# A change to a kernel

A Trainium2 kernel in raw Bass. Each change is traced through the code before it is run; then its result is given, and at the end why.

## The inputs

From the reference program:

~~~python
D_MODEL = 1024
BATCH = 1
SEQ = 256
DEPTH = 2
N_A = DEPTH // 2
N_B = DEPTH - N_A
GLA_HEADS = 4
GLA_QK = D_MODEL // 2
GLA_V = D_MODEL
GLA_HEAD_K = GLA_QK // GLA_HEADS
GLA_HEAD_V = GLA_V // GLA_HEADS
GATE_RANK = 16
GATE_TAU = 16.0
GLA_CHUNK = 64
GLA_IN = 2 * GLA_QK + 2 * GLA_V + GATE_RANK
SB_HEADS = 16
SB_HEAD_DIM = D_MODEL // SB_HEADS
BLOCK_Q = 128
D_FF = 4 * D_MODEL
DEEPNORM_ALPHA = (2.0 * DEPTH) ** 0.25
DEEPNORM_BETA = (8.0 * DEPTH) ** -0.25
LN_EPS = 1e-5
RMS_EPS = 1e-6
HEAD_DIM = 64
N_FOX_HEADS = D_MODEL // (2 * HEAD_DIM)
N_RET_HEADS = D_MODEL // (2 * HEAD_DIM)
FOX_WIDTH = N_FOX_HEADS * HEAD_DIM
RET_WIDTH = N_RET_HEADS * HEAD_DIM
MIX_WIDTH = FOX_WIDTH + RET_WIDTH
D_FF_2 = -(-8 * D_MODEL // (3 * 128)) * 128
CONV_WIDTH = 3
PLE_DIM = 256
Q_BLOCK = 128
RET_CHUNK = 128
ROPE_BASE = 10000.0
NORM_EPS = 1e-6
GN_EPS = 1e-5
IN_SIZES = (FOX_WIDTH, FOX_WIDTH, FOX_WIDTH, N_FOX_HEADS, RET_WIDTH, RET_WIDTH, RET_WIDTH, RET_WIDTH)
def setup_inputs(seed=0):
    out = dict(first_inputs(seed))
    for name, value in second_inputs(seed + 1).items():
        if name != "x":
            out[name + "_2"] = value
    return out
def setup_inputs(seed=0):
    import zlib
    import numpy as np
    out = dict(_drawn_inputs(seed))
    spreads = {}
    factors = {'gla_b_a': 4.48,
     'gla_norm_g': 8.0,
     'forget_bias_2': 25.52,
     'conv_b_2': 8.0,
     'ple_norm_w_2': 5.037}
    for name, (base, spread) in spreads.items():
        noise = np.random.default_rng([zlib.crc32(name.encode()), seed]).standard_normal(out[name].shape)
        drawn = base * np.exp(spread * noise) if base else spread * noise
        out[name] = __import__('jax').numpy.asarray(drawn.astype(out[name].dtype))
    for name, factor in factors.items():
        out[name] = (out[name] * factor).astype(out[name].dtype)
    return out
~~~

## The kernel

This version passes the check below. Parts that the changes do not touch are left out, as marked.

~~~python
import concourse.bass as bass
from concourse import mybir
from contextlib import ExitStack
import numpy as np
S = 256
D = 1024
NT = D // 128
FF = 4096
FF2 = 2816
DEPTH = 2
CW = 2048
N_UP = FF // 256
N_FF = FF2 // 256
FT = FF2 // 128
ALPHA = (2.0 * DEPTH) ** 0.25
LN_EPS, RMS_EPS = 1e-5, 1e-6
GN_EPS = LN_EPS
GLA_H, SB_H, FOX_H, RET_H = 4, 16, 8, 8
GLA_SCALE = 128 ** -0.5
C_GLA_IN = 0
C_GLA_O = C_GLA_IN + 12
C_MLP = [C_GLA_O + 4, 0]
# ... lines 23 to 27 left out
C_IN = [C_B2 + PER_B2 * n for n in range(DEPTH)]
C_OUT = [c + 14 for c in C_IN]
C_FFN = [c + 18 for c in C_IN]
# ... lines 31 to 33 left out
RAW, SPLIT = 6, 3
AHEAD = 2
FREE = dict(gla_in=0, mlp0=12, sb_in=12 + N_UP, mlp1=24 + N_UP, in0=24 + 2 * N_UP, in1=38 + 2 * N_UP)
ZERO = dict(mlp0=0, mlp1=1, ffn0=2, ffn1=3)
H_OF = {1: 0, 2: 4, 3: 8, 5: 12, 7: 16, 11: 18}
# ... lines 39 to 43 left out
def build_program(nc, xT, wstream, wa1, wa2, wf, fbias, pT, params, consts, decay, out):
# ... lines 45 to 47 left out
    with ctx:
        def sb(name, shape, dt=f32):
            return ctx.enter_context(nc.sbuf_tensor(name, shape, dt))
        def sem(name):
            return ctx.enter_context(nc.semaphore(name))
        raw = sb("raw", [128, RAW, CW])
        whi = sb("whi", [128, SPLIT, CW], f32r)
        wlo = sb("wlo", [128, SPLIT, CW], f32r)
        hT = sb("hT", [128, NT, S])
        xhi = sb("xhi", [128, NT, S], f32r)
        xlo = sb("xlo", [128, NT, S], f32r)
        y = sb("y", [128, NT, S])
        sq = sb("sq", [128, NT, S])
        qT = sb("qT", [128, NT, S])
        kT = sb("kT", [128, NT, S])
        v = sb("v", [128, 2, D])
        gT = sb("gT", [128, NT, S])
# ... lines 65 to 79 left out
        def par(name, i):
            return pv[:, PV[name] + i:PV[name] + i + 1]
        ident, blk, tri, neg, perm = (const(n, 128) for n in ("ident", "blk", "tri", "neg", "perm"))
        ones = const("ones", 128)
# ... lines 84 to 87 left out
        yf, sqf, qf, kf, gf = (flat(t) for t in (y, sq, qT, kT, gT))
        rs = misc[:, 2048:3072]
        rs1 = misc[:, 2048:2304]
        dec = misc[:, 0:2048].rearrange("p (h s) -> p h s", h=RET_H)
        def wide(ap, n):
            return ap.unsqueeze(1).to_broadcast([ap.shape[0], n, ap.shape[1]])
        def pair(t, j):
            return t[:, 2 * j:2 * j + 2, :]
        def two(ap):
            return ap.rearrange("p (t s) -> p t s", t=2)
        acc = ctx.enter_context(nc.psum_tensor("acc", [128, NT, S], f32))
        ring = ctx.enter_context(nc.psum_tensor("ring", [128, 4, 512], f32))
        def bank(i):
            return ring[:, i, :]
        def acc_bank(i):
            return acc[:, 2 * i:2 * i + 2, :].rearrange("p t s -> p (t s)")
        def in_bank(j):
            return j if j < 4 else j % 2
        raw_in = [sem(f"raw_in{i}") for i in range(RAW)]
        hi_made, lo_made = sem("hi_made"), sem("lo_made")
        chunk_used = sem("chunk_used")
        gemm_free = sem("gemm_free")
        const_in, x_in, par_in, dec_in, p_in = (sem(n) for n in ("const_in", "x_in", "par_in", "dec_in", "p_in"))
        out_made, out_in = sem("out_made"), sem("out_in")
        acc_zero, acc_done, out_done = sem("acc_zero"), sem("acc_done"), sem("out_done")
        xh_made, x_made, h_made = sem("xh_made"), sem("x_made"), sem("h_made")
        y_made, mean_done, yc_made = sem("y_made"), sem("mean_done"), sem("yc_made")
        sq_made, var_done, rs_made = (sem(n) for n in ("sq_made", "var_done", "rs_made"))
        hid_sq, hid_hi, hid_lo = sem("hid_sq"), sem("hid_hi"), sem("hid_lo")
        a_copied, conv_step, conv_made, gelu_made = (sem(n) for n in ("a_copied", "conv_step", "conv_made", "gelu_made"))
# ... lines 118 to 124 stand in the diff
         g_ud, g_st, g_od, g_sq, g_var, g_rs) = (sem("gla_" + n) for n in (
             "a1_done", "a1_copied", "gate_done", "ln", "cum", "exp", "kend", "dec", "attd", "attc", "attm",
             "ktd", "ktc", "ud", "st", "od", "sq", "var", "rs"))
        s_z, s_ln, s_sp, s_L, s_lw, s_w, s_wm, s_o = (sem("sb_" + n) for n in ("z", "ln", "sp", "L", "lw", "w", "wm", "o"))
        f_log, f_logit, f_ln, f_cum, f_z, f_mx, f_e, f_p, f_td, f_tc, f_o = (
            sem("fox_" + n) for n in ("log", "logit", "lnf", "cum", "z", "mx", "e", "p", "td", "tc", "o"))
        r_rot, r_rdy, r_s, r_m, r_o, r_c, r_mean, r_yc, r_sq, r_var, r_rs = (
            sem("ret_" + n) for n in ("rot", "rdy", "s", "m", "o", "c", "mean", "yc", "sq", "var", "rs"))
        class Own:
            def __init__(self, eng, s):
                self.eng, self.s, self.n = eng, s, 0
            def mark(self, ins):
                self.n += 1
                ins.then_inc(self.s, 1)
# ... lines 139 to 141 left out
            def sync(self, ins):
                self.need(self.mark(ins))
        block = ctx.enter_context(nc.Block())
        @block.sync
        def _(sp):
# ... lines 147 to 149 left out
            with sp.Fori(1, N_CHUNKS // RAW) as m:
                for j in range(RAW):
                    sp.wait_ge(lo_made, m * RAW + (j + 1 - RAW))
                    sp.dma_start(raw[:, j, :], wstream[m * RAW + j]).then_inc(raw_in[j], 16)
            for c in range(N_CHUNKS // RAW * RAW, N_CHUNKS):
                sp.wait_ge(lo_made, c + 1 - RAW)
# ... lines 156 to 160 left out
        def split_hi(act, c, m=0):
            if c >= N_CHUNKS:
                return
            act.wait_ge(raw_in[c % RAW], m * 16 + 16 * (c // RAW + 1))
            if c >= SPLIT:
                act.wait_ge(chunk_used, m * RAW + (c - SPLIT + 1))
            act.copy(whi[:, c % SPLIT, :], raw[:, c % RAW, :]).then_inc(hi_made, 1)
        def split_lo(dve, c, m=0):
            if c >= N_CHUNKS:
                return
            dve.wait_ge(hi_made, m * RAW + (c + 1))
            if c >= SPLIT:
                dve.wait_ge(chunk_used, m * RAW + (c - SPLIT + 1))
            dve.tensor_tensor(wlo[:, c % SPLIT, :], raw[:, c % RAW, :], whi[:, c % SPLIT, :].bitcast(f32),
                              ALU.subtract).then_inc(lo_made, 1)
        @block.tensor
        def _(pe):
            def three(o, l1, l2, r1, r2, start, stop, **kw):
                pe.matmul(o, l1, r1, start=start, stop=False, **kw)
                pe.matmul(o, l1, r2, start=False, stop=False, **kw)
                return pe.matmul(o, l2, r1, start=False, stop=stop, **kw)
            def gemm(c, b, x_need=None, tokens_out=False, m=0):
# ... lines 183 to 185 left out
                if x_need is not None:
                    for k in range(NT):
                        if k % 2 == 0:
                            pe.wait_ge(x_made, 4 * x_need + k // 2 + 1)
                        for t in range(2):
                            w = slice(k * 256 + t * 128, k * 256 + t * 128 + 128)
                            mm = three(outs[t], wh[:, w], wl[:, w], xhi[:, k, :], xlo[:, k, :], k == 0 and t == 0,
                                       k == NT - 1, skip_group_check=True)
                    mm.then_inc(chunk_used, 1)
                    return
                for t in range(2):
                    for k in range(NT):
                        if tokens_out:
                            tok, w = slice(t * 128, t * 128 + 128), slice(k * 256, k * 256 + 256)
                            mm = three(outs[t], xhi[:, k, tok], xlo[:, k, tok], wh[:, w], wl[:, w], k == 0, k == NT - 1)
                        else:
                            w = slice(k * 256 + t * 128, k * 256 + t * 128 + 128)
                            mm = three(outs[t], wh[:, w], wl[:, w], xhi[:, k, :], xlo[:, k, :], k == 0, k == NT - 1)
                mm.then_inc(chunk_used, 1)
            def down(c, s, m=0, last=False):
                pe.wait_ge(lo_made, m * RAW + (c + 1))
                for k in range(2):
                    for t in range(NT):
                        w = slice(k * D + t * 128, k * D + t * 128 + 128)
                        mm = three(acc[:, t, :], whi[:, c % SPLIT, w], wlo[:, c % SPLIT, w], hhi[:, s, k, :],
                                   hlo[:, s, k, :], False, False, skip_group_check=True)
                        if last and k == 1 and t % 2 and t < NT - 1:
                            mm.then_inc(acc_done, 1)
                mm.then_inc(chunk_used, 1)
            def sums(src, made, base, o, done):
                for t in range(NT):
                    if t % 2 == 0:
                        pe.wait_ge(made, base + t // 2 + 1)
                    mm = pe.matmul(o, ones, src[:, t, :], start=(t == 0), stop=(t == NT - 1))
                mm.then_inc(done, 1)
            def layer_norm(n):
# ... lines 222 to 228 stand in the diff
                for j in range(4):
                    pe.wait_ge(y_made, 4 * (6 + 3 * L) + j + 1)
                    for k in range(2):
                        for t in (2 * j, 2 * j + 1):
                            w = slice(k * D + t * 128, k * D + t * 128 + 128)
                            mm = three(acc[:, t, :], whi[:, c % SPLIT, w], wlo[:, c % SPLIT, w], hhi[:, 2, k, :],
                                       hlo[:, 2, k, :], k == 0 and t % 2 == 0, k == 1, skip_group_check=True)
                mm.then_inc(chunk_used, 1)
# ... lines 237 to 242 stand in the diff
                        pe.wait_ge(gemm_free, free + j - 3)
                    gemm(c + j, j % 4, x_need if j == 0 else None, j in tokens)
                    if j in between:
                        between[j]()
                pe.wait_ge(gemm_free, free + n)
            def mlp(n, x_need):
                c0, free, h0 = C_MLP[n], FREE[f"mlp{n}"], N_UP * n
                gemm(c0, 0, x_need)
                pe.wait_ge(acc_zero, ZERO[f"mlp{n}"] + 1)
                with pe.Fori(0, (N_UP - 1) // 3) as m:
                    for i in range(1, 4):
                        cu = c0 + 2 * i - 1
# ... lines 255 to 260 left out
            def ffn(L, x_need):
                c0, b = C_FFN[L], N_FF * L
# ... lines 263 to 280 left out
            def scores(b, l, r):
                pe.matmul(b[:, 0:256], l[:, 0:128], r, start=True, stop=False, skip_group_check=True)
                return pe.matmul(b[:, 256:384], l[:, 128:256], r[:, 128:256], start=False, stop=False,
                                 skip_group_check=True)
            def values(t, h, col, W):
                o = acc[head(h), t, :]
                pe.matmul(o, v[:, 0, col:col + 64], W[:, 0:256], start=True, stop=False, skip_group_check=True)
                return pe.matmul(o[:, 128:256], v[:, 1, col:col + 64], W[:, 256:384], start=False, stop=True,
                                 skip_group_check=True)
            def gate_input():
# ... lines 291 to 293 left out
                for k in range(NT):
                    mm = pe.matmul(acc[0:16, 0, :], wa1_sb[:, k, :], hT[:, k, :], start=(k == 0), stop=(k == NT - 1))
                mm.then_inc(a1_done, 1)
            def gate_logits():
                pe.wait_ge(a1_copied, 1)
                for h in range(GLA_H):
                    mm = pe.matmul(acc[:, 2 + h, :], wa2_sb[:, h * 128:h * 128 + 128], a1_sb,
                                   start=(h % 2 == 0), stop=True, skip_group_check=True)
                mm.then_inc(gate_done, 1)
            wide_product(C_GLA_IN, 12, FREE["gla_in"], 0, range(4, 8), {0: gate_input, 1: gate_logits})
            for h in range(GLA_H):
                pe.wait_ge(g_kend, h + 1)
                for t in range(2):
                    mm = pe.transpose(ring[:, t, h * 128:h * 128 + 128], kT[:, 4 + h, t * 128:t * 128 + 128], ident)
            mm.then_inc(g_ktd, 1)
            pe.wait_ge(g_dec, 1)
            for t in range(2):
                tok = slice(t * 128, t * 128 + 128)
                for h in range(GLA_H):
                    mm = pe.matmul(ring[:, 2 + t, h * 128:h * 128 + 128], kT[:, h, tok], qT[:, h, tok],
                                   start=True, stop=True)
                mm.then_inc(g_attd, 1)
            pe.wait_ge(g_ktc, 1)
            keT = two(yf[:, 0:1024])
            for n in range(3):
                r = slice(64 * (n % 2), 64 * (n % 2) + 64)
                if n:
                    pe.wait_ge(g_st, n)
                for h in range(GLA_H):
                    mm = pe.matmul(ring[:, h // 2, (h % 2) * 256:(h % 2) * 256 + 256],
                                   keT[r, n // 2, h * 128:h * 128 + 128], v[r, n // 2, h * 256:h * 256 + 256],
                                   start=True, stop=True)
                mm.then_inc(g_ud, 1)
# ... lines 327 to 332 stand in the diff
                    for t in range(2):
                        pe.matmul(acc[:, 2 * h + e, t * 128:t * 128 + 128], v[:, t, ec:ec + 128],
                                  attm[:, t, h * 128:h * 128 + 128], start=True, stop=False, skip_group_check=True)
                        for n in (2 * t, 2 * t + 1):
                            if n:
                                sc = (n - 1) * 1024 + ec
                                mm = pe.matmul(acc[:, 2 * h + e, n * 64:n * 64 + 64], misc[:, sc:sc + 128],
# ... lines 340 to 353 stand in the diff
            wide_product(C_SB_IN, 12, FREE["sb_in"], 3, range(4, 8), {})
            for i in range(SB_H + 4):
                if i < SB_H:
                    h = i
                    if h >= 4:
                        pe.wait_ge(s_w, h - 3)
                    scores(bank(h % 4), kT[head(h), h // 2, :], qT[head(h), h // 2, :]).then_inc(s_z, 1)
                if 0 <= i - 2 < SB_H:
                    h = i - 2
                    b, L = bank(h % 4), yf[:, (h % 2) * 384:(h % 2) * 384 + 384]
                    pe.wait_ge(s_L, h + 1)
                    pe.matmul(b[:, 0:256], tri, L[:, 0:256], start=False, stop=False, skip_group_check=True)
                    pe.matmul(b[:, 128:256], neg, L[:, 256:384], start=False, stop=False, skip_group_check=True)
                    pe.matmul(b[:, 256:384], tri, L[:, 256:384], start=False, stop=True,
                              skip_group_check=True).then_inc(s_lw, 1)
                if 0 <= i - 4:
                    h = i - 4
                    pe.wait_ge(s_wm, h + 1)
                    values(h // 2, h, h * 64, sqf[:, (h % 3) * 384:(h % 3) * 384 + 384]).then_inc(s_o, 1)
# ... lines 373 to 376 left out
            for L in range(DEPTH):
                X = 6 + 4 * L
                def norm_and_forget():
# ... lines 380 to 382 left out
                    for k in range(NT):
                        mm = pe.matmul(acc[0:FOX_H, 0, :], wf_sb[:, L, k, :], hT[:, k, :], start=(k == 0),
                                       stop=(k == NT - 1))
                    mm.then_inc(f_log, 1)
                def scale_column():
                    pe.wait_ge(rs_made, 4 + 3 * L + 1)
                    for t in range(2):
                        mm = pe.matmul(acc[:, 4, t:t + 1], rs1[:, t * 128:t * 128 + 128], ident[:, 0:1],
                                       start=(t == 0), stop=True, skip_group_check=True)
                    mm.then_inc(r_col_done, 1)
                def rotate(n):
# ... lines 394 to 398 left out
                    for t in range(4, NT):
                        mm = pe.matmul(acc[:, t, :], perm, (kT if n else qT)[:, t, :], start=(t % 2 == 0),
                                       stop=True, skip_group_check=True)
                    mm.then_inc(r_rot, 1)
                def fox_step(i):
                    done = FOX_H * L
                    if i < FOX_H:
# ... lines 406 to 414 left out
                        pe.matmul(b[:, 0:128], ones[0:FOX_H, :], nc_h[:, 0:128], start=False, stop=False,
                                  skip_group_check=True)
                        pe.matmul(b[:, 128:384], ones[0:FOX_H, :], nc_h, start=False, stop=True,
                                  skip_group_check=True).then_inc(f_z, 1)
# ... lines 419 to 427 left out
                    if 0 <= i - 2:
# ... lines 429 to 432 left out
                        values(h // 2, h, h * 64,
                               sqf[:, 1152 + (h % 2) * 384:1536 + (h % 2) * 384]).then_inc(f_o, 1)
# ... lines 435 to 446 left out
                for i in range(RET_H + 2):
                    if i < RET_H:
# ... lines 449 to 458 left out
                        scores(bank((2 + h) % 4), kT[head(h), t, :], qT[head(h), t, :]).then_inc(r_s, 1)
                    if i >= 2:
                        h = i - 2
                        pe.wait_ge(r_m, RET_H * L + h + 1)
                        values(4 + h // 2, h, 512 + h * 64,
                               sqf[:, (h % 3) * 384:(h % 3) * 384 + 384]).then_inc(r_o, 1)
                for j in range(2):
# ... lines 466 to 489 stand in the diff
                    if j == 3:
                        pe.wait_ge(rs_made, 4 + 3 * L + 3)
# ... lines 492 to 498 stand in the diff
            for dst, src in ((pv[:, :], params), (wa1_sb[:, :, :], wa1), (wa2_sb[:, :], wa2), (wf_sb[:, :, :, :], wf),
                             (fb_sb[:, :], fbias)):
                act.dma_start(dst, src).then_inc(par_in, 16)
            act.dma_start(cst[:, :], consts).then_inc(const_in, 16)
            def x_high(X, src, waits):
                for j in range(4):
                    act.wait_ge(*waits(j))
                    act.copy(pair(xhi, j), src(j)).then_inc(xh_made, 1)
            def from_h(X):
                return lambda j: (h_made, H_OF[X] + j + 1)
            def squares(n, src, made, base):
                for j in range(4):
                    act.wait_ge(made, base + j + 1)
                    act.activation(pair(sq, j), pair(src, j), ACT.Square).then_inc(sq_made, 1)
            def power(r, psum, scale, eps):
                own.sync(act.activation(r, psum, ACT.Ln, bias=eps_col[eps], scale=scale))
                return act.activation(r, r, ACT.Exp, scale=-0.5)
            def inverse_root(n, psum, eps):
                act.wait_ge(var_done, n + 1)
                power(rs1, psum, 1 / D, eps).then_inc(rs_made, 1)
# ... lines 519 to 521 left out
            def weighted_high(n, w, i0, j):
                act.wait_ge(y_made, 4 * (4 + n) + j + 1)
                for t in (2 * j, 2 * j + 1):
                    ins = act.activation(xhi[:, t, :], hT[:, t, :], ACT.Copy, scale=par(w, i0 + t))
                ins.then_inc(xh_made, 1)
            def squares_of_h(n):
                squares(4 + n, hT, y_made, 4 * (4 + n))
            def evacuate(c, n, dest, between):
                for j in range(n):
                    split_hi(act, c + j + AHEAD)
                    act.wait_ge(chunk_used, c + j + 1)
# ... lines 533 to 541 left out
            def ahead(c, n):
                for j in range(n):
                    split_hi(act, c + j + AHEAD)
            def mlp(n):
                c0, free, h0 = C_MLP[n], FREE[f"mlp{n}"], N_UP * n
# ... lines 547 to 561 left out
            def ffn(L):
                c0, b = C_FFN[L], N_FF * L
# ... lines 564 to 592 left out
            def a1_copy():
                act.wait_ge(a1_done, 1)
                act.copy(a1_sb, acc[0:16, 0, :]).then_inc(a1_copied, 1)
            def gate_ln():
# ... lines 597 to 603 left out
                act.activation(sqf[:, 0:1024], sqf[:, 0:1024], ACT.Ln, bias=1.0).then_inc(g_ln, 1)
            def gate_exp():
                act.wait_ge(g_cum, 2)
                act.activation(yf[:, 0:1024], yf[:, 0:1024], ACT.Exp, scale=1 / 16).then_inc(g_exp, 1)
                act.activation(sqf[:, 0:1024], yf[:, 1024:2048], ACT.Exp, scale=1 / 16).then_inc(g_exp, 1)
                act.activation(sqf[:, 1024:2048], yf[:, 1024:2048], ACT.Exp, scale=-1 / 16).then_inc(g_exp, 1)
            def gla_dest(j):
                if j < 4:
                    return pair(qT if j < 2 else kT, j % 2), None, None
                if j < 8:
                    return v_part(j - 4), None, None
                return pair(gT, j - 8), ACT.Silu, 1.0
            evacuate(C_GLA_IN, 12, gla_dest, {0: a1_copy, 1: gate_ln, 4: gate_exp})
            load_exp_ln()
            act.wait_ge(g_ktd, 1)
            own.mark(act.copy(yf[:, 0:512], ring[:, 0, :]))
            act.copy(yf[:, 512:1024], ring[:, 1, :]).then_inc(g_ktc, 1)
# ... lines 621 to 634 stand in the diff
            mlp(0)
            ln_part(1)
            x_high(3, lambda j: pair(hT, j), from_h(3))
            def sb_dest(j):
                if j < 4:
                    return pair(kT, j), None, None
                if j < 8:
# ... lines 642 to 644 left out
            for i in range(SB_H + 2):
                if i < SB_H:
                    h = i
                    a, b = gf[:, (h % 2) * 384:(h % 2) * 384 + 384], bank(h % 4)[:, 0:384]
# ... lines 649 to 667 left out
            for L in range(DEPTH):
                X = 6 + 4 * L
# ... lines 670 to 774 left out
        def _(dve):
            own = Own(dve, dve_own)
            def x_low(X, src, js=range(4)):
                for j in js:
                    dve.wait_ge(xh_made, 4 * X + j + 1)
                    dve.tensor_tensor(pair(xlo, j), src(j), pair(xhi, j).bitcast(f32), ALU.subtract).then_inc(x_made, 1)
            def ahead(c, n):
                for j in range(n):
                    split_lo(dve, c + j + AHEAD)
            def zero_acc(s, n):
                dve.wait_ge(s, n)
                dve.memset(acc[:, :, :], 0.0).then_inc(acc_zero, 1)
            def residual(j, psum):
                dve.scalar_tensor_tensor(pair(y, j), pair(hT, j), ALPHA, psum, ALU.mult, ALU.add).then_inc(y_made, 1)
            def layer_norm(n, X):
                dve.wait_ge(y_made, 4 * n + 4)
                dve.wait_ge(mean_done, n + 1)
                for j in range(4):
                    dve.scalar_tensor_tensor(pair(y, j), wide(bank(0)[:, 0:S], 2), -1 / D, pair(y, j), ALU.mult,
                                             ALU.add).then_inc(yc_made, 1)
                dve.wait_ge(yc_made, 4 * n + 4)
                dve.wait_ge(rs_made, n + 1)
                for j in range(4):
                    own.sync(dve.tensor_tensor(pair(y, j), pair(y, j), wide(rs1, 2), ALU.mult))
                    for t in (2 * j, 2 * j + 1):
                        ins = dve.tensor_scalar(hT[:, t, :], y[:, t, :], par("ln_g", 8 * n + t), par("ln_b", 8 * n + t),
                                                ALU.mult, ALU.add)
                    ins.then_inc(y_made if X is None else h_made, 1)
                    for i in ([j - 1] if j else []) + ([3] if j == 3 else []):
                        if X is None:
                            weighted_low(6, "attn_w", 0, [i])
                        else:
                            x_low(X, lambda i: pair(hT, i), [i])
            def weighted_low(X, w, i0, js=range(4)):
                for j in js:
                    dve.wait_ge(xh_made, 4 * X + j + 1)
                    for t in (2 * j, 2 * j + 1):
# ... lines 812 to 817 stand in the diff
                    for t in (2 * j, 2 * j + 1):
                        ins = dve.scalar_tensor_tensor(y[:, t, :], hT[:, t, :], par("fin_w", t), rs1, ALU.mult, ALU.mult)
                    ins.then_inc(out_made, 1)
            def mlp(n):
                c0, free, h0 = C_MLP[n], FREE[f"mlp{n}"], N_UP * n
                def hidden(i, m=0):
                    s = i % 3
                    dve.wait_ge(gemm_free, m * 3 + (free + i + 1))
                    dve.tensor_tensor(pair(kT, s), pair(qT, s), pair(qT, s), ALU.mult).then_inc(hid_sq, 1)
                    dve.wait_ge(hid_sq, m * 3 + (h0 + i + 1))
                    dve.wait_ge(hid_hi, m * 3 + (h0 + i + 1))
                    dve.tensor_tensor(hlo[:, s, :, :], pair(kT, s), hhi[:, s, :, :].bitcast(f32),
                                      ALU.subtract).then_inc(hid_lo, 1)
                split_lo(dve, c0 + AHEAD)
                hidden(0)
                with dve.Fori(0, (N_UP - 1) // 3) as m:
                    for i in range(1, 4):
                        cu = c0 + 2 * i - 1
                        split_lo(dve, cu + AHEAD, m)
# ... lines 837 to 842 stand in the diff
                else:
                    dve.wait_ge(chunk_used, c + 1)
            def ffn(L):
                c0, b = C_FFN[L], N_FF * L
                pads = qf[:, 0:1032].rearrange("p (a s) -> p a s", a=4)[:, :, 0:2]
                own.sync(dve.memset(pads, 0.0))
                def a_part(c, i, m=0):
                    s = i % 2
                    dve.wait_ge(chunk_used, m * RAW + (c + 1))
                    pad = qf[:, s * 516:s * 516 + 516].rearrange("p (t s) -> p t s", t=2)
                    dve.tensor_tensor(pad[:, :, 2:258], two(bank(2 * s)), wide(rs1, 2), ALU.mult).then_inc(a_copied, 1)
                def conv(i, m=0):
                    s = i % 2
                    dve.wait_ge(a_copied, m * 2 + (b + i + 1))
                    for step in range(3):
                        for t in range(2):
# ... lines 859 to 862 left out
                            if step == 0:
                                bias = pv[:, bass.ds(tile + (PV["conv_b"] + L * FT), 1)]
                                ins = dve.tensor_scalar(o, qf[:, at:at + 256], w, bias, ALU.mult, ALU.add)
                            else:
                                ins = dve.scalar_tensor_tensor(o, qf[:, at:at + 256], w, o, ALU.mult, ALU.add)
                        ins.then_inc(conv_step if step < 2 else conv_made, 1)
                        if step < 2:
                            dve.wait_ge(conv_step, m * 4 + (2 * (b + i) + step + 1))
                def gated(c, i, m=0):
# ... lines 872 to 874 left out
                    dve.tensor_tensor(a, a, wide(rs1, 2), ALU.mult).then_inc(gelu_scaled, 1)
                    dve.wait_ge(gelu_scaled, m * 2 + (b + i + 1))
                    dve.wait_ge(chunk_used, m * RAW + (c + 1))
# ... lines 878 to 910 left out
            for L in range(DEPTH):
                w = pv[:, PV["attn_w"] + 8 * L:PV["attn_w"] + 8 * L + 8].unsqueeze(2).to_broadcast([128, NT, FOX_H])
                ins = dve.tensor_tensor(wf_sb[:, L, :, :], wf_sb[:, L, :, :], w, ALU.mult)
# ... lines 914 to 932 left out
            for h in range(GLA_H):
                dve.tensor_tensor(kT[:, 4 + h, :], kT[:, h, :], y[:, h, :], ALU.mult).then_inc(g_kend, 1)
            split_lo(dve, 6 + AHEAD)
            dve.wait_ge(g_exp, 3)
            dve.wait_ge(g_kend, GLA_H)
            own.mark(dve.scalar_tensor_tensor(qf[:, 0:1024], qf[:, 0:1024], GLA_SCALE, sqf[:, 0:1024], ALU.mult, ALU.mult))
            dve.tensor_tensor(kf[:, 0:1024], kf[:, 0:1024], sqf[:, 1024:2048], ALU.mult).then_inc(g_dec, 1)
            for c in range(7, 12):
                split_lo(dve, c + AHEAD)
            for n in range(3):
                dve.wait_ge(g_ud, n + 1)
                for h in range(GLA_H):
                    u = ring[:, h // 2, (h % 2) * 256:(h % 2) * 256 + 256]
                    at = n * 1024 + h * 256
                    if n == 0:
                        ins = dve.tensor_copy(misc[:, at:at + 256], u)
                    else:
                        d = sqf[:, h * 256 + n * 64 + 63:h * 256 + n * 64 + 64]
                        ins = dve.scalar_tensor_tensor(misc[:, at:at + 256], misc[:, at - 1024:at - 768], d, u,
# ... lines 952 to 967 stand in the diff
                    split_lo(dve, c + j + AHEAD)
                    dve.wait_ge(chunk_used, c + j + 1)
                    residual(j, two(bank(j)))
            def after_mlp(n):
                for j in range(4):
# ... lines 973 to 979 stand in the diff
            layer_norm(1, 3)
            ahead(C_SB_IN, 12)
            for h in range(SB_H):
                s = (h % 2) * 384
                dve.wait_ge(s_ln, h + 1)
                if h >= 2:
                    dve.wait_ge(s_lw, h - 1)
                dve.scalar_tensor_tensor(yf[:, s:s + 384], bank(h % 4)[:, 0:384], 0.0, gf[:, s:s + 384], ALU.max,
                                         ALU.add).then_inc(s_sp, 1)
            x_low(4, lambda j: pair(acc, j))
            zero_acc(x_made, 20)
            after_product(C_SB_O, 2)
            layer_norm(2, 5)
            mlp(1)
            after_mlp(1)
            layer_norm(3, None)
            def add_to_h(j, psum):
                dve.tensor_tensor(pair(hT, j), pair(hT, j), psum, ALU.add).then_inc(y_made, 1)
            for L in range(DEPTH):
                X = 6 + 4 * L
# ... lines 1000 to 1005 stand in the diff
                dve.wait_ge(f_log, L + 1)
                dve.tensor_tensor(cum[:, 1, :], acc[0:FOX_H, 0, :], rs1[0:FOX_H, :], ALU.mult).then_inc(f_logit, 1)
                def scaled(j, dest, scale=1.0):
                    dve.wait_ge(chunk_used, C_IN[L] + j + 1)
                    if j in (6, 12):
                        dve.wait_ge(gemm_free, FREE[f"in{L}"] + j)
                    dve.scalar_tensor_tensor(dest, two(bank(in_bank(j))), scale, wide(rs1, 2), ALU.mult,
                                             ALU.mult).then_inc(gemm_free, 1)
                scaled(0, pair(qT, 0), 0.125)
                dve.wait_ge(f_ln, L + 1)
                own.sync(dve.tensor_scalar(cum[:, 1, :], cum[:, 1, :], fb_sb[:, L:L + 1], 0.0, ALU.add, ALU.min))
                own.sync(dve.tensor_tensor(cum[:, 1, :], cum[:, 1, :], cum[:, 0, :], ALU.subtract))
                own.sync(dve.tensor_tensor_scan(cum[:, 2, :], cst[0:FOX_H, CONST["ones"]:CONST["ones"] + S], cum[:, 1, :],
                                                0.0, ALU.mult, ALU.add))
                dve.scalar_tensor_tensor(y[0:FOX_H, :, :], wide(cum[:, 2, :], FOX_H), -1.0,
                                         ident[0:FOX_H, 0:FOX_H].unsqueeze(2).to_broadcast([FOX_H, FOX_H, S]),
                                         ALU.mult, ALU.mult).then_inc(f_cum, 1)
# ... lines 1023 to 1027 left out
                def rotary(n):
# ... lines 1029 to 1032 left out
                    dve.tensor_tensor(t, t, turned, ALU.add).then_inc(r_rdy, 1)
                for j in range(4, 14):
# ... lines 1035 to 1055 left out
                    if h < FOX_H:
# ... lines 1057 to 1059 left out
                        dve.tensor_scalar(P[:, 128:384], P[:, 128:384], st[:, 7:8], None, ALU.mult).then_inc(f_p, 1)
# ... lines 1061 to 1067 left out
                for h in range(RET_H):
# ... lines 1069 to 1073 left out
                    dve.tensor_tensor(sqf[:, s + 256:s + 384], b[:, 256:384], dec[:, h, 0:128],
                                      ALU.mult).then_inc(r_m, 1)
# ... lines 1076 to 1079 left out
                for j in range(2):
                    dve.wait_ge(r_mean, 2 * L + j + 1)
                    dve.scalar_tensor_tensor(pair(y, 2 + j), pair(acc, 2 + j), -1 / 64, pair(y, 2 + j), ALU.mult,
                                             ALU.add).then_inc(r_yc, 1)
                dve.wait_ge(r_yc, 2 * L + 2)
                for j in range(2):
                    r, t = rs[:, j * 512:j * 512 + 512], yf[:, 1024 + j * 512:1536 + j * 512]
                    dve.wait_ge(r_rs, 2 * L + j + 1)
                    own.sync(dve.tensor_tensor(t, t, r, ALU.mult))
                    dve.wait_ge(silu_made, 2 * L + j + 1)
                    dve.tensor_tensor(t, t, gf[:, j * 512:j * 512 + 512], ALU.mult).then_inc(h_made, 1)
                    x_low(X + 1, lambda i: pair(y, i), [2 + j])
                split_lo(dve, C_OUT[L] + 1 + AHEAD)
# ... lines 1093 to 1111 stand in the diff
                    if j == 0:
                        dve.wait_ge(rs_made, 4 + 3 * L + 3)
                    dve.wait_ge(chunk_used, C_GATE[L] + j + 1)
                    dve.tensor_tensor(pair(kT, j), two(bank(j)), wide(rs1, 2), ALU.mult).then_inc(z_scaled, 1)
                    if j == 3 and L + 1 < DEPTH:
                        weighted_low(X + 4, "attn_w", 8 * L + 8, (0, 1))
                    dve.wait_ge(sig_made, 4 * L + j + 1)
                    own.sync(dve.tensor_tensor(pair(kT, j), pair(kT, j), pair(acc, j), ALU.mult))
                    add_to_h(j, pair(kT, j))
            final_norm()
        @block.gpsimd
        def _(pool):
            own = Own(pool, pool_own)
# ... lines 1125 to 1136 left out
            for i in range(SB_H + 2):
# ... lines 1138 to 1140 left out
                if i >= 2:
                    h = i - 2
                    pool.wait_ge(s_w, h + 1)
                    strict(sqf[:, (h % 3) * 384:(h % 3) * 384 + 384]).then_inc(s_wm, 1)
def _tiles(a, n=None):
    return np.ascontiguousarray(a.reshape(-1, 128, a.shape[-1]).transpose(1, 0, 2))
def _cols(w):
    n = w.shape[1] // 256
    return w.reshape(NT, 128, n, 256).transpose(2, 1, 0, 3).reshape(n, 128, CW)
def _rows(w):
    n = w.shape[0] // 256
# ... lines 1152 to 1158 stand in the diff
        for s in range(1, N_UP):
            parts.extend([up[s:s + 1], down[s - 1:s]])
        parts.append(down[N_UP - 1:])
    mlp(0)
    parts.extend([_cols(i["kv_w"]), _cols(i["sb_w_q"][0]), _cols(i["sb_w_o"][0])])
    mlp(1)
    for n in range(DEPTH):
        w = i["w_in_2"][n]
        fq, fk, fv, rq, rk, rv, rg = (w[:, a:a + 512] for a in (0, 512, 1024, 1544, 2056, 2568, 3080))
        parts.extend(_cols(p) for p in (fq, fk, fv, rq, rk, rv, rg))
        parts.append(_rows(i["w_out_2"][n]))
        up, down = i["w_up_2"][n], _rows(i["w_down_2"][n])
        a, g = _cols(up[:, :FF2]), _cols(up[:, FF2:])
# ... lines 1172 to 1176 left out
    return np.concatenate(parts, axis=0)
# ... lines 1178 to 1183 left out
def _constants():
# ... lines 1185 to 1192 left out
    parts = dict(ident=p == f, ones=np.ones((128, 256)), blk=p // 64 == f // 64, tri=-(p >= f).astype(float),
# ... lines 1194 to 1226 left out
~~~

## The check

Each version is built for the chip and then run in the instruction-level simulator with its race detector on. The run must end, and the outputs must be finite and agree with the reference within bounds. A version can fail by a data race, a semaphore race, a deadlock, NaN or inf, wrong values, a read of memory that it has not written, or a refusal by the build. The simulator fills memory that was never written with NaN and refuses most reads of bytes that still belong to an earlier tile.

## Change 1, to the kernel above

~~~diff
--- before.py
+++ after.py
@@ -118,7 +118,7 @@
         prod_made, prod_hi, prod_lo = sem("prod_made"), sem("prod_hi"), sem("prod_lo")
         p_hi, p_lo, sig_made = sem("p_hi"), sem("p_lo"), sem("sig_made")
         wf_made, r_col_done, r_col_copied = sem("wf_made"), sem("r_col_done"), sem("r_col_copied")
-        silu_made = sem("silu_made")
+        silu_made, sq_summed = sem("silu_made"), sem("sq_summed")
         z_scaled, gelu_scaled = sem("z_scaled"), sem("gelu_scaled")
         dve_own, act_own, pool_own = sem("dve_own"), sem("act_own"), sem("pool_own")
         (a1_done, a1_copied, gate_done, g_ln, g_cum, g_exp, g_kend, g_dec, g_attd, g_attc, g_attm, g_ktd, g_ktc,
@@ -222,7 +222,8 @@
                 sums(y, y_made, 4 * n, bank(0)[:, 0:S], mean_done)
                 sums(sq, sq_made, 4 * n, bank(1)[:, 0:S], var_done)
             def squares_sum(n, o):
-                sums(sq, sq_made, 4 * (4 + n), o, var_done)
+                pe.wait_ge(sq_summed, n + 1)
+                pe.matmul(o, ones, sq[:, 0, :], start=True, stop=True).then_inc(var_done, 1)
             def ple_projection(c, L):
                 pe.wait_ge(lo_made, c + 1)
                 pe.wait_ge(p_lo, L + 1)
@@ -237,6 +238,25 @@
             def product(c, x_need):
                 for j in range(4):
                     gemm(c + j, j, x_need if j == 0 else None)
+            def product_by_rows(c0, X, before_high, after_first):
+                for j in range(4):
+                    c = c0 + j
+                    pe.wait_ge(lo_made, c + 1)
+                    pe.wait_ge(x_made, 4 * X + j + 1)
+                    for half in range(2):
+                        if j == 0 and half and before_high is not None:
+                            pe.wait_ge(*before_high)
+                        for k in range(2):
+                            for t in range(4 * half, 4 * half + 4):
+                                w = slice(k * D + t * 128, k * D + t * 128 + 128)
+                                mm = three(bank(t // 2)[:, (t % 2) * 256:(t % 2) * 256 + 256], whi[:, c % SPLIT, w],
+                                           wlo[:, c % SPLIT, w], xhi[:, 2 * j + k, :], xlo[:, 2 * j + k, :],
+                                           j == 0 and k == 0 and t % 2 == 0, j == 3 and k == 1, skip_group_check=True)
+                                if j == 3 and k == 1 and t % 2 and t < NT - 1:
+                                    mm.then_inc(out_done, 1)
+                    mm.then_inc(chunk_used, 1)
+                    if j == 0 and after_first is not None:
+                        after_first()
             def wide_product(c, n, free, x_need, tokens, between):
                 for j in range(n):
                     if j >= 4:
@@ -327,6 +347,12 @@
             pe.wait_ge(g_attm, 2)
             pe.wait_ge(g_st, 3)
             attm = two(sqf[:, 1024:2048])
+            def variance(h):
+                pe.wait_ge(g_sq, h + 1)
+                for e in range(2):
+                    mm = pe.matmul(ring[:, 2 + h // 2, (h % 2) * 256:(h % 2) * 256 + 256], ones, kT[:, 2 * h + e, :],
+                                   start=(e == 0), stop=(e == 1))
+                mm.then_inc(g_var, 1)
             for h in range(GLA_H):
                 for e in range(2):
                     ec = h * 256 + e * 128
@@ -340,14 +366,10 @@
                                                qT[:, h, n * 64:n * 64 + 64], start=False, stop=True,
                                                skip_group_check=True)
                 mm.then_inc(g_od, 1)
-            for h in range(GLA_H):
-                pe.wait_ge(g_sq, h + 1)
-                for e in range(2):
-                    mm = pe.matmul(ring[:, 2 + h // 2, (h % 2) * 256:(h % 2) * 256 + 256], ones, sq[:, 2 * h + e, :],
-                                   start=(e == 0), stop=(e == 1))
-                if h % 2:
-                    mm.then_inc(g_var, 1)
-            product(C_GLA_O, 1)
+                if h:
+                    variance(h - 1)
+            variance(GLA_H - 1)
+            product_by_rows(C_GLA_O, 1, (g_rs, GLA_H), None)
             layer_norm(0)
             mlp(0, 2)
             layer_norm(1)
@@ -466,24 +488,12 @@
                     pe.wait_ge(r_c, 2 * L + j + 1)
                     pe.matmul(acc_bank(2 + j), blk, yf[:, 1024 + j * 512:1536 + j * 512], start=True,
                               stop=True).then_inc(r_mean, 1)
-                for j in range(4):
-                    c = C_OUT[L] + j
-                    pe.wait_ge(lo_made, c + 1)
-                    pe.wait_ge(x_made, 4 * (X + 1) + j + 1)
-                    for k in range(2):
-                        for t in range(NT):
-                            w = slice(k * D + t * 128, k * D + t * 128 + 128)
-                            mm = three(bank(t // 2)[:, (t % 2) * 256:(t % 2) * 256 + 256], whi[:, c % SPLIT, w],
-                                       wlo[:, c % SPLIT, w], xhi[:, 2 * j + k, :], xlo[:, 2 * j + k, :],
-                                       j == 0 and k == 0 and t % 2 == 0, j == 3 and k == 1, skip_group_check=True)
-                            if j == 3 and k == 1 and t % 2 and t < NT - 1:
-                                mm.then_inc(out_done, 1)
-                    mm.then_inc(chunk_used, 1)
-                    if j == 0:
-                        for e in range(2):
-                            pe.wait_ge(r_sq, 2 * L + e + 1)
-                            pe.matmul(acc_bank(2 + e), blk, sqf[:, e * 512:e * 512 + 512], start=True,
-                                      stop=True).then_inc(r_var, 1)
+                def variances():
+                    for e in range(2):
+                        pe.wait_ge(r_sq, 2 * L + e + 1)
+                        pe.matmul(acc_bank(2 + e), blk, sqf[:, e * 512:e * 512 + 512], start=True,
+                                  stop=True).then_inc(r_var, 1)
+                product_by_rows(C_OUT[L], X + 1, None, variances)
                 ffn(L, X + 2)
                 ple_projection(C_PROJ[L], L)
                 for j in range(4):
@@ -492,7 +502,7 @@
                     gemm(C_GATE[L] + j, j, X + 3 if j == 0 else None)
                     if j == 0:
                         squares_sum(3 * L + 2, bank(3)[:, 0:S])
-            squares_sum(6, bank(0)[:, 0:S])
+            sums(sq, sq_made, 4 * (4 + 6), bank(0)[:, 0:S], var_done)
         @block.scalar
         def _(act):
             own = Own(act, act_own)
@@ -621,14 +631,26 @@
             for t in range(2):
                 act.wait_ge(g_attd, t + 1)
                 act.copy(sqf[:, 1024 + t * 512:1536 + t * 512], ring[:, 2 + t, :]).then_inc(g_attc, 1)
-            for h in range(GLA_H):
-                act.wait_ge(g_od, h + 1 if h < 2 else GLA_H)
-                act.activation(pair(sq, h), pair(acc, h), ACT.Square).then_inc(g_sq, 1)
-            for j in range(2):
-                act.wait_ge(g_var, j + 1)
-                power(rs[:, j * 512:j * 512 + 512], bank(2 + j), 1 / 256, RMS_EPS).then_inc(g_rs, 1)
-            x_high(1, lambda j: pair(y, j), from_h(1))
-            ahead(C_GLA_O, 4)
+            split_hi(act, C_GLA_O + AHEAD)
+            def squares_of_o(h):
+                act.wait_ge(g_od, h + 1)
+                act.activation(pair(kT, h), pair(acc, h), ACT.Square).then_inc(g_sq, 1)
+            def inverse_root_of_o(h):
+                act.wait_ge(g_var, h + 1)
+                power(rs[:, h * 256:h * 256 + 256], ring[:, 2 + h // 2, (h % 2) * 256:(h % 2) * 256 + 256], 1 / 256,
+                      RMS_EPS).then_inc(g_rs, 1)
+            def high_of_o(h):
+                act.wait_ge(h_made, H_OF[1] + h + 1)
+                act.copy(pair(xhi, h), pair(y, h)).then_inc(xh_made, 1)
+            for i in range(GLA_H + 3):
+                if i < GLA_H:
+                    squares_of_o(i)
+                if 0 <= i - 1 < GLA_H:
+                    inverse_root_of_o(i - 1)
+                if 0 <= i - 3:
+                    high_of_o(i - 3)
+            for j in range(1, 4):
+                split_hi(act, C_GLA_O + j + AHEAD)
             ln_part(0)
             x_high(2, lambda j: pair(hT, j), from_h(2))
             act.dma_start(misc[:, 0:2048], decay).then_inc(dec_in, 16)
@@ -812,6 +834,11 @@
                         ins = dve.scalar_tensor_tensor(xlo[:, t, :], hT[:, t, :], par(w, i0 + t),
                                                        xhi[:, t, :].bitcast(f32), ALU.mult, ALU.subtract)
                     ins.then_inc(x_made, 1)
+            def sum_squares(n):
+                dve.wait_ge(sq_made, 4 * (4 + n) + 4)
+                own.sync(dve.tensor_tensor(sq[:, 0:4, :], sq[:, 0:4, :], sq[:, 4:8, :], ALU.add))
+                own.sync(dve.tensor_tensor(sq[:, 0:2, :], sq[:, 0:2, :], sq[:, 2:4, :], ALU.add))
+                dve.tensor_tensor(sq[:, 0, :], sq[:, 0, :], sq[:, 1, :], ALU.add).then_inc(sq_summed, 1)
             def final_norm():
                 dve.wait_ge(rs_made, 4 + 6 + 1)
                 for j in range(4):
@@ -837,6 +864,11 @@
                         hidden(i, m)
                         split_lo(dve, cu + 1 + AHEAD, m)
                 split_lo(dve, c0 + 2 * N_UP - 1 + AHEAD)
+            def rows_ready(inst, c, j):
+                if j < 3:
+                    dve.wait_ge(out_done, 3 * inst + j + 1)
+                else:
+                    dve.wait_ge(chunk_used, c + 4)
             def acc_ready(inst, c, j):
                 if j < 3:
                     dve.wait_ge(acc_done, 3 * inst + j + 1)
@@ -952,16 +984,18 @@
                                                        ALU.mult, ALU.add)
                 ins.then_inc(g_st, 1)
                 dve.wait_ge(g_st, n + 1)
-            for j in range(2):
-                dve.wait_ge(g_rs, j + 1)
-                for h in (2 * j, 2 * j + 1):
-                    own.sync(dve.tensor_tensor(pair(y, h), pair(acc, h), wide(rs[:, h * 256:h * 256 + 256], 2), ALU.mult))
-                    for e in range(2):
-                        t = 2 * h + e
-                        ins = dve.scalar_tensor_tensor(y[:, t, :], y[:, t, :], par("gla_g", e), gT[:, t, :],
-                                                       ALU.mult, ALU.mult)
-                    ins.then_inc(h_made, 1)
-                    x_low(1, lambda i: pair(y, i), [h])
+            split_lo(dve, C_GLA_O + AHEAD)
+            for h in range(GLA_H):
+                dve.wait_ge(g_rs, h + 1)
+                own.sync(dve.tensor_tensor(pair(y, h), pair(acc, h), wide(rs[:, h * 256:h * 256 + 256], 2), ALU.mult))
+                for e in range(2):
+                    t = 2 * h + e
+                    ins = dve.scalar_tensor_tensor(y[:, t, :], y[:, t, :], par("gla_g", e), gT[:, t, :],
+                                                   ALU.mult, ALU.mult)
+                ins.then_inc(h_made, 1)
+                if h:
+                    x_low(1, lambda i: pair(y, i), [h - 1])
+            x_low(1, lambda i: pair(y, i), [GLA_H - 1])
             zero_acc(x_made, 8)
             def after_product(c, n):
                 for j in range(4):
@@ -973,7 +1007,11 @@
                     acc_ready(ZERO[f"mlp{n}"], C_MLP[n] + 2 * N_UP - 1, j)
                     residual(j, pair(acc, j))
             dve.wait_ge(x_made, 8)
-            after_product(C_GLA_O, 0)
+            for j in range(1, 4):
+                split_lo(dve, C_GLA_O + j + AHEAD)
+            for j in range(4):
+                rows_ready(0, C_GLA_O, j)
+                residual(j, two(bank(j)))
             layer_norm(0, 2)
             mlp(0)
             after_mlp(0)
@@ -1000,6 +1038,7 @@
                 if L:
                     weighted_low(X, "attn_w", 8 * L, (2, 3))
                     split_lo(dve, C_IN[L] - 1 + AHEAD)
+                sum_squares(3 * L)
                 split_lo(dve, C_IN[L] + AHEAD)
                 split_lo(dve, C_IN[L] + 1 + AHEAD)
                 dve.wait_ge(rs_made, 4 + 3 * L + 1)
@@ -1093,19 +1132,18 @@
                 zero_acc(x_made, 4 * (X + 1) + 4)
                 split_lo(dve, C_OUT[L] + 2 + AHEAD)
                 for j in range(4):
-                    if j < 3:
-                        dve.wait_ge(out_done, 3 * L + j + 1)
-                    else:
-                        dve.wait_ge(chunk_used, C_OUT[L] + 4)
+                    rows_ready(L + 1, C_OUT[L], j)
                     add_to_h(j, two(bank(j)))
                 weighted_low(X + 2, "ffn_w", 8 * L)
                 split_lo(dve, C_OUT[L] + 3 + AHEAD)
+                sum_squares(3 * L + 1)
                 ffn(L)
                 for j in range(4):
                     acc_ready(ZERO[f"ffn{L}"], C_FFN[L] + 3 * N_FF - 1, j)
                     add_to_h(j, pair(acc, j))
                 weighted_low(X + 3, "ple_w", 8 * L)
                 split_lo(dve, C_PROJ[L] + AHEAD)
+                sum_squares(3 * L + 2)
                 for j in range(4):
                     if j < 3:
                         split_lo(dve, C_GATE[L] + j + AHEAD)
@@ -1152,7 +1190,7 @@
     return w.reshape(n, 2, 128, D).transpose(0, 2, 1, 3).reshape(n, 128, CW)
 def _stream(i):
     w = i["gla_w_in"][0]
-    parts = [_cols(w[:, 0:3072]), _cols(i["gla_w_o"][0])]
+    parts = [_cols(w[:, 0:3072]), _rows(i["gla_w_o"][0])]
     def mlp(n):
         up, down = _cols(i["mlp_w_up"][n]), _rows(i["mlp_w_down"][n])
         parts.append(up[0:1])
~~~

### Trace

1. The hunks, in order.
- New semaphore `sq_summed`.
- PE `squares_sum`: waits `sq_summed >= n+1`, one matmul on `sq[:, 0, :]`.
- PE `product_by_rows`: ring banks 0..3, `x_made`, `out_done`, optional `before_high`.
- PE `variance(h)`: reads `kT` tiles 2h, 2h+1, writes `ring[:, 2 + h // 2, ...]`, `g_var` per head.
- PE GLA loop: `variance(h - 1)` interleaved; output product by rows with `(g_rs, GLA_H)`.
- PE `C_OUT` product moved into the helper.
- The final norm calls `sums` directly.
- ACT: squares into `kT`, inverse root per head, `xhi` copies interleaved, `split_hi` calls split up.
- DVE `sum_squares`, `rows_ready`.
- DVE GLA normalisation per head; residual through `rows_ready(0, ...)`.
- DVE three `sum_squares` calls per layer; `rows_ready(L + 1, ...)`.
- Host: `gla_w_o` laid out by `_rows`.

2. `variance` and `inverse_root_of_o` share ring banks. Heads 0 and 1 use bank 2 (columns 0:256 and 256:512), heads 2 and 3 use bank 3. Before the change `if h % 2: mm.then_inc(g_var, 1)` released ACT only after both halves of a bank were written, and ACT read `bank(2 + j)` whole. Now `g_var` rises per head.
PE order: od0, od1, var0, od2, var1, od3, var2, var3. ACT order: sq0; sq1, inv0; sq2, inv1; sq3, inv2, high0; inv3, high1; high2; high3.
Does ACT's read of bank 2 columns 0:256 in inv0 overlap PE's write of columns 256:512 in var1? inv0 waits `g_var >= 1`. var1 waits only `g_sq >= 2`, which sq1 raises, and sq1 stands before inv0 on ACT. PE has no wait on `g_rs` inside `variance`. So var1 is ordered neither before nor after inv0: after var0, PE runs od2 and var1 while ACT runs the Ln of inv0. Both touch all 128 partitions. The Trainium skill, "PSUM — Partial Sum Buffer", states that two engines on one bank and quadrant collide even at disjoint columns, and that guarding must go by bank, not address. This is an unordered PSUM bank conflict.

3. The same for bank 3. var3 waits `g_sq >= 4`, raised by sq3; inv2 follows sq3 on ACT and waits `g_var >= 3`. On PE var3 follows var2 directly, so once var2 increments `g_var`, ACT starts reading columns 0:256 of bank 3 just as var3 writes columns 256:512. Nothing orders the pair, and here the overlap in time is close to certain. var2 against inv1 is on different banks; var2 waits `g_sq >= 3`.

4. The written-bits in `variance`. var1's `start=True` clears bank 2's bits but not var0's data, and var0's group has stopped by then. Values would be right apart from the conflict. The od matmuls between go to `acc` banks.

5. `acc` banks. Tiles are 1 KiB, so `pair(acc, h)` is bank h. `squares_of_o(h)` now waits `g_od >= h+1`, and PE's later od writes go to banks above h. DVE reads `pair(acc, h)` after `g_rs >= h+1`, which comes after var h and so after sq h completed. At that moment ACT reads other banks (sq h+2 on bank h+2). The old wait for `GLA_H` at h ≥ 2 existed because `pair(sq, 2..3)` overlaps `attm = sqf[:, 1024:2048]`, which od still reads; moving the squares to `kT` removes that overlap.

6. `kT` as the new target. Its earlier readers are the transposes and the `g_attd` matmuls on PE, and DVE's `g_kend` and `g_dec` ops. ACT waited `g_ktd >= 1` and `g_attd >= 2` before; PE's `g_attd` matmuls follow `g_dec`, which follows `g_kend`. The od matmuls read `v`, `attm`, `misc`, `qT`. Ring banks 2, 3 were copied out by ACT before `g_attm >= 2`, on which PE waits; the mask step between `g_attc` and `g_attm` is left out. `variance(h)` reads tiles that sq h wrote, behind `g_sq`. `rs = misc[:, 2048:3072]` overlaps the state of n = 2 (`at = 2048 + h*256`), which od reads at `sc = 2048 + ec` for n = 3.

7. Following that overlap. inv h writes `misc[:, 2048 + h*256 : +256]`; od h reads the same columns, `ec = h*256 + e*128`. inv h waits `g_var >= h+1`, issued after od h+1, and var h waited on sq h, which waited `g_od >= h+1`. Later heads read higher columns. The write is ordered after its only reader.

8. `product_by_rows(C_GLA_O, ...)` with `C_GLA_O = 12`. Half 0 writes banks 0, 1, last read by DVE under `g_st >= 3`, which PE waited for. Half 1 writes banks 2, 3 after `g_rs >= 4`, so after inv3. Start flags: first matmul per bank at j = 0, k = 0, t even; the odd tile finds its bits clear and overwrites. At j = 3, k = 1: t = 1, 3 raise `out_done` in half 0, t = 5 in half 1, t = 7 raises `chunk_used`. DVE reads bank 0 after t = 1 while PE writes bank 1 onward; bank 0 gets no later write. Counts: GLA gives 1..3, layer L gives `3*(L+1)+j+1`, matching `rows_ready(L + 1, ...)`. `_rows` gives 4 chunks of shape (128, 2048) indexed `k * D + t * 128`, rows 256j + 128k, matching `xhi[:, 2 * j + k, :]`.

9. Weight splitting, for a cycle. `split_hi(14)` waits `chunk_used >= 12`, met after the input product. ACT then does high0..3 before `split_hi(15)`, which needs `chunk_used >= 13`, that is j = 0, needing `x_made >= 5` and `g_rs >= 4`; both come earlier on DVE and ACT. DVE: h = 1 calls `x_low([0])`, needing high0, which needs `h_made >= 1` from h = 0 and follows inv2; inv2 needs var2, free of DVE. `split_lo(15..17)` need `chunk_used` 13..15; PE j = 1, 2 use chunks 13, 14, already split, and j = 3 needs chunk 15, split after j = 0. No cycle.

10. `sum_squares`. It waits `sq_made >= 4*(4+n)+4`, all four pairs, and its three ops are chained by `own.sync`. All operands are SBUF, fp32, partition 0. `sq_summed` counts n+1 for n = 0..5, and n = 6 uses `sums`. The next ACT write of `sq` against PE's read and the calls `squares_sum(3L)`, `squares_sum(3L+1)` lie in lines left out. For n = 3L+2 PE runs gemm j = 0, needing `x_made` from `weighted_low(X + 3)`, before the sum; DVE's `split_lo(C_PROJ[L] + AHEAD)` needs only a chunk before the projection. No cycle is visible.

11. Weighing. Counts, layout and waits for the product close in steps 5 to 10. Steps 2 and 3 leave PE writes and ACT reads of the same ring bank with no ordering on any schedule, met early in the GLA layer, first var1 against inv0 on bank 2. The columns are disjoint, so a detector working by bytes alone would let the version through; the Trainium skill does not say how the simulator's detector divides PSUM, but the check counts bank conflicts as races. The forecast is a data race through a PSUM bank conflict.

Verdict before the run: it fails with a data race (chance of passing: 17 in 100).

### Result

The version failed with a data race.

~~~text
PsumBankConflict: PSUM bank conflict (core 0): PE WRITE(ring) and the earlier Activation READ(ring) both use PSUM bank 6, partitions 0-31, and nothing orders them: the earlier instruction is Activation instruction #54 and engine PE is only synchronized with Activation instructions through #53.
Prior Instruction I-6759 : ACT Activation wait:S[gla_var]>=1 out=[dt.float32@misc_set+2048:[[3072, 128], [1, 256]]] in=[dt.float32@ring_set+1024:[[2048, 128], [1, 256]], dt.float32@cst_set+2049:[[2050, 128], [1, 1]], 0.00390625, 0] func=ActivationFunctionType.Ln  update:S[act_own]++1
Current Instruction I-832 :  PE Matmult wait:S[gla_sq]>=2 out=[dt.float32@ring_set+1280:[[2048, 128], [1, 256]]] in=[dt.float32@kT_set+512:[[2048, 128], [1, 256]], dt.float32@cst_set+128:[[2050, 128], [1, 128]]] start_tensor_calc=True stop_tensor_calc=False tile_size=(128, 128) tile_position=(0, 0) 
~~~

## Trying a fix

Steps 2 and 3 found it. Activation #54, `gla_var>=1`, reads `ring_set+1024`; PE I-832, `gla_sq>=2`, writes `ring_set+1280`: both PSUM bank 6, `bank(2)` of the ring. `variance(3)` meets `inverse_root_of_o(2)` likewise in `bank(3)`. Each head needs its own bank; a wait would also do, but would stall PE.

~~~diff
--- before.py
+++ after.py
@@ -351,5 +351,5 @@
                 pe.wait_ge(g_sq, h + 1)
                 for e in range(2):
-                    mm = pe.matmul(ring[:, 2 + h // 2, (h % 2) * 256:(h % 2) * 256 + 256], ones, kT[:, 2 * h + e, :],
+                    mm = pe.matmul(bank(h)[:, 0:256], ones, kT[:, 2 * h + e, :],
                                    start=(e == 0), stop=(e == 1))
                 mm.then_inc(g_var, 1)
@@ -638,5 +638,5 @@
             def inverse_root_of_o(h):
                 act.wait_ge(g_var, h + 1)
-                power(rs[:, h * 256:h * 256 + 256], ring[:, 2 + h // 2, (h % 2) * 256:(h % 2) * 256 + 256], 1 / 256,
+                power(rs[:, h * 256:h * 256 + 256], bank(h)[:, 0:256], 1 / 256,
                       RMS_EPS).then_inc(g_rs, 1)
             def high_of_o(h):
~~~

No bank is shared by two heads. Banks 0 and 1 are free after `g_st >= 3`. The product's first half reuses them behind `x_made >= 5`, which needs `high_of_o(0)`, placed after `inverse_root_of_o(2)` on ACT; the second half waits for `g_rs >= 4`. Counts stay as they were. The main risk is a second fault behind this one, such as the reuse of `sq` by `sum_squares` near left-out lines; a pass is more likely than not. Chance of passing: 77 in 100.

The patched version passed the check.

The run confirms that with `bank(h)[:, 0:256]` the conflict is gone and no other fault shows in the simulator; it was not run on a chip. The patch cures the fault, adds no wait and keeps the per-head overlap. "Each head needs its own bank" is too strong: two heads may share one if a wait orders write and read, as the wait of `variance(2)` for `g_sq >= 3` already does for heads 0 and 2, since `squares_of_o(2)` follows `inverse_root_of_o(0)` on ACT. No run tested the two patched lines apart.

## Why change 1 failed

The rule that decides is in the Trainium skill, "PSUM — Partial Sum Buffer": two engines on one bank and quadrant at the same time collide even at disjoint columns. The message applies the same rule to accesses that nothing orders. In the kernel before change 1, `if h % 2: mm.then_inc(g_var, 1)` held ACT back until both halves of the bank were written.

On a chip, an overlap in time would raise `PSUM_COLLISION` and likely give ACT wrong variances (not run).

The trace in hindsight. Step 2 decided it. The result settles the doubt of step 11: the detector judges two engines' accesses to PSUM by bank and quadrant, not by bytes. The second fault, found in step 3, is absent from the patched version, where var3 writes ring bank 3 and inv2 reads ring bank 2. Its "close to certain" overlap is not run. Step 8 holds for the failing version; in the patched version the last readers of ring banks 0 and 1 before the product are inv0 and inv1 on ACT. Step 6 (the mask step) and step 10 (two `squares_sum` calls, the next write of `sq`) rested on left-out lines. The patched version keeps them and passes in the simulator.

To carry over. When a change lets one engine access part of a PSUM bank sooner, look for another engine's access to the same bank and 32-partition quadrant, at any columns. Check that a chain of waits orders the two accesses themselves, and not only an earlier instruction of one of the engines.
